# A change to a kernel

A Trainium2 kernel in Tile. Each change is traced through the code before it is run; then its result is given, and at the end why.

## The inputs

From the reference program:

~~~python
D_MODEL = 2048
BATCH = 1
SEQ = 256
DEPTH = 1
D_MIX = D_MODEL
HEAD_DIM = 64
NSA_HEADS = 16
NSA_KV_GROUPS = 2
NSA_REP = NSA_HEADS // NSA_KV_GROUPS
NSA_WIDTH = NSA_HEADS * HEAD_DIM
KV_WIDTH = NSA_KV_GROUPS * HEAD_DIM
CMP_BLOCK = 32
CMP_STRIDE = 16
CMP_HIDDEN = 256
SEL_BLOCK = 64
SEL_TOPK = 16
WINDOW = 512
Q_BLOCK = 128
FORCED_SCORE = 1.0e4
SSM_WIDTH = D_MIX - NSA_WIDTH
SSM_HEADDIM = 64
SSM_HEADS = SSM_WIDTH // SSM_HEADDIM
SSM_GROUPS = 4
SSM_REP = SSM_HEADS // SSM_GROUPS
SSM_STATE = 128
CONV_WIDTH = 4
CHUNK = 256
XBC_WIDTH = SSM_WIDTH + 2 * SSM_GROUPS * SSM_STATE
ROPE_THETA = 500000.0
ROT_DIM = HEAD_DIM // 4
N_EXPERT_GROUPS = 4
EXPERTS_PER_GROUP = 8
N_EXPERTS = N_EXPERT_GROUPS * EXPERTS_PER_GROUP
EXPERT_TOPK = 2
D_EXPERT = 512
MOE_BLOCK = 128
DEEPNORM_ALPHA = (2 * DEPTH) ** 0.25
DEEPNORM_BETA = (8 * DEPTH) ** -0.25
NORM_EPS = 1e-5
PROJ_WIDTHS = (NSA_WIDTH, 6 * KV_WIDTH, 3 * NSA_HEADS, SSM_WIDTH, XBC_WIDTH, SSM_HEADS)
~~~

The reference program's inputs, by name, type and shape:

~~~text
x: float32 [1, 256, 2048]
positions: int32 [1, 256]
w_in: float32 [1, 2048, 4928]
cmp_k_pe: float32 [1, 32, 64]
cmp_k_w1: float32 [1, 2048, 256]
cmp_k_b1: float32 [1, 256]
cmp_k_w2: float32 [1, 256, 64]
cmp_v_pe: float32 [1, 32, 64]
cmp_v_w1: float32 [1, 2048, 256]
cmp_v_b1: float32 [1, 256]
cmp_v_w2: float32 [1, 256, 64]
conv_w: float32 [1, 4, 1, 2048]
conv_b: float32 [1, 2048]
dt_bias: float32 [1, 16]
a_log: float32 [1, 16]
d_skip: float32 [1, 16]
ssm_norm_w: float32 [1, 1024]
w_out: float32 [1, 2048, 2048]
ln1_g: float32 [1, 2048]
ln1_b: float32 [1, 2048]
w_router_group: float32 [1, 2048, 4]
b_router_group: float32 [1, 4]
w_router_expert: float32 [1, 2048, 32]
b_router_expert: float32 [1, 32]
w_gate: float32 [1, 32, 2048, 512]
w_up: float32 [1, 32, 2048, 512]
w_down: float32 [1, 32, 512, 2048]
ln2_g: float32 [1, 2048]
ln2_b: float32 [1, 2048]
~~~

## The kernel

This version passes the check below. Parts that the changes do not touch are left out, as marked.

~~~python
import math
from contextlib import ExitStack
import numpy as np
import concourse.bass as bass
import concourse.tile as tile
from concourse import mybir
from concourse._compat import with_exitstack
F32 = mybir.dt.float32
F32R = mybir.dt.float32r
BF16 = mybir.dt.bfloat16
I32 = mybir.dt.int32
AF = mybir.ActivationFunctionType
OP = mybir.AluOpType
X = mybir.AxisListType.X
PSUM = bass.MemoryType.PSUM
P = 128
T = 256
D = 2048
KT = D // P
NEG = -1.0e30
ALPHA = 2.0 ** 0.25
EPS = 1e-5
TINY = float(np.finfo(np.float32).tiny)
INV_FREQ = (np.float32(500000.0) ** (-np.arange(0, 16, 2, dtype=np.float32) / np.float32(16))).astype(np.float32)
TWO_PI_1 = 6.28125
TWO_PI_2 = float(np.float32(2 * math.pi - 6.28125))
TWO_PI_3 = float(np.float32(2 * math.pi - 6.28125 - float(np.float32(2 * math.pi - 6.28125))))
MAGIC = 12582912.0
NE = 32
CAP = 64
FE = 512
NBLK = 7
RAW = (0, 1, 2, 3)
SPLIT = ((4, 5), (6, 7), (8, 9))
XT_HI, XT_LO = (10, 11), (12, 13)
QS = (14, 15)
KS = 16
YN_HI, YN_LO = 17, 18
XBC = (19, 20)
XTOK = (19, 20)
EARLY, CMP = 16, 19
CW1 = ((14, 15), (17, 18))
KHL, QHL = 20, (17, 20)
DXS, U2, ZS = 14, 15, 16
YS_HI, YS_LO = 10, 11
ACC = (12, 13)
HP = (10, 11)
RT = 19
XGS = 19
RING = (20, 14, 16, 15, 21, 22, 23, 17, 18, 0, 1, 2, 3, 8, 9, 4, 5, 6, 7) + ACC
WORK = 23
CHUNKS = ["a", "kv", "q0", "q1", "x0", "x1", "x2", "x3", "z0", "z1"]
COLUMNS = [("conv_w", 64), ("conv_b", 16), ("ssm_norm_w", 8), ("cmp_k_b1", 2), ("cmp_v_b1", 2),
           ("cmp_k_pe", 16), ("cmp_v_pe", 16), ("ln1_g", 16), ("ln1_b", 16)]
def bcast_rows(ap, n=P):
    return bass.AP(tensor=ap.tensor, offset=ap.offset, ap=[[0, n]] + [list(d) for d in ap.ap])
@with_exitstack
def block_kernel(ctx: ExitStack, tc: tile.TileContext, I: dict, out: bass.AP):
    nc = tc.nc
    pe, dve, act, pool = nc.tensor, nc.vector, nc.scalar, nc.gpsimd
    consts = ctx.enter_context(tc.tile_pool(name="consts", bufs=1))
    big = ctx.enter_context(tc.tile_pool(name="big", bufs=1))
    ps = ctx.enter_context(tc.tile_pool(name="ps", bufs=1, space=PSUM))
    ctx.enter_context(tc.manual_schedule())
    BANKS = {"acc": 3, "s": 2, "t": 2, "o": 1}
    def bank(tag, name, dt=F32):
        return ps.tile([P, 512], dt, name=name, tag=tag, bufs=BANKS[tag])
    extra = {}
    def slot(i, name, dt=F32):
        if i > 20:
            return extra[0].tile([P, 2048], dt, name=name, tag=f"s{i}")
        return big.tile([P, 2048], dt, name=name, tag=f"s{i}")
    def f(ap):
        return ap.bitcast(F32)
    x_raw = [slot(XTOK[h], f"xraw{h}") for h in range(2)]
    def load_x(c):
        nc.sync.dma_start(x_raw[c // 2][:, 1024 * (c % 2):1024 * (c % 2) + 1024], I["x_t"][c])
    early = slot(EARLY, "early")
    ident = consts.tile([P, P], F32, name="ident")
    dve.memset(ident, 1.0)
    pool.affine_select(ident, ident, pattern=[[1, P]], compare_op=OP.is_equal, fill=0.0, base=0,
                       channel_multiplier=-1)
    fctx = ExitStack()
    fr = fctx.enter_context(tc.tile_pool(name="front", bufs=1))
    wk = fctx.enter_context(tc.tile_pool(name="fwork", bufs=2))
    pos_i = fr.tile([P, 2], I32, name="pos_i")
    nc.scalar.dma_start(pos_i, I["positions"][0].rearrange("(a p) -> p a", p=P))
    posc_i = fr.tile([16, 1], I32, name="posc_i")
    dve.memset(posc_i, 0)
    pa = I["positions"]
    nc.scalar.dma_start(posc_i[0:15, :], bass.AP(tensor=pa.tensor, offset=pa.offset + 31, ap=[[16, 15], [1, 1]]))
    heads = fr.tile([P, 48], F32, name="heads")
    dtb, nega, dsk = [heads[:, 16 * j:16 * j + 16] for j in range(3)]
    columns = fr.tile([P, 284], F32, name="columns")
    pcol, cw2v = columns[:, :156], columns[:, 156:].rearrange("p (k c) -> p k c", k=2)
    off, at = {}, 0
    for n, r in COLUMNS:
        off[n] = at
        at += r
    def load_small():
        nc.scalar.dma_start(heads, bcast_rows(I["heads"]))
        nc.scalar.dma_start(columns, I["columns"])
    def load_small2():
        nc.sync.dma_start(ln1.rearrange("p j k -> p (j k)"), I["ln1_pk"])
    identb = fr.tile([P, P], BF16, name="identb")
    identr = fr.tile([P, P], F32R, name="identr")
    maskb = fr.tile([P, P], BF16, name="maskb")
    dve.memset(maskb, 0.0)
    pool.affine_select(maskb, maskb, pattern=[[-1, P]], compare_op=OP.is_ge, fill=NEG, base=0,
                       channel_multiplier=1)
    sel = early[:, 1568:1696].rearrange("p (j c) -> p j c", j=2)
    dve.memset(sel, 1.0)
    for j in range(2):
        pool.affine_select(sel[:, j], sel[:, j], pattern=[[-2, 64]], compare_op=OP.is_equal, fill=0.0, base=-j,
                           channel_multiplier=1)
    tri = fr.tile([P, T], F32, name="tri")
    dve.memset(tri, 1.0)
    pool.affine_select(tri, tri, pattern=[[1, T]], compare_op=OP.is_ge, fill=0.0, base=0,
                       channel_multiplier=-1)
    cm01 = fr.tile([P, 2, 16], F32, name="cm01")
    dve.memset(cm01, 1.0)
    pool.affine_select(cm01, cm01, pattern=[[P, 2], [-16, 16]], compare_op=OP.is_ge, fill=0.0, base=-31,
                       channel_multiplier=1)
    blockm = fr.tile([P, 8], F32, name="blockm")
    dve.memset(blockm, 1.0)
    pool.affine_select(blockm, blockm, pattern=[[-16, 8]], compare_op=OP.is_ge, fill=0.0, base=0,
                       channel_multiplier=1)
    pool.affine_select(blockm, blockm, pattern=[[16, 8]], compare_op=OP.is_ge, fill=0.0, base=15,
                       channel_multiplier=-1)
    oh2 = early[:64, 1408:1440].rearrange("p (j c) -> p j c", j=2)
    dve.memset(oh2, 1.0)
    for j in range(2):
        pool.affine_select(oh2[:, j], oh2[:, j], pattern=[[-1, 16]], compare_op=OP.is_equal, fill=0.0, base=-32 * j,
                           channel_multiplier=1)
    psel2 = early[:, 1280:1408].rearrange("p (j v c) -> p j v c", j=2, v=2)
    dve.memset(psel2, 1.0)
    for j in range(2):
        pool.affine_select(psel2[:, j], psel2[:, j], pattern=[[-64, 2], [-1, 32]], compare_op=OP.is_equal, fill=0.0,
                           base=-32 * j, channel_multiplier=1)
    psel = early[:, 1696:1760].rearrange("p (v c) -> p v c", v=2)
    dve.tensor_add(psel, psel2[:, 0], psel2[:, 1])
    ones = consts.tile([P, P], F32, name="ones")
    dve.memset(ones, 1.0)
    onesb = consts.tile([P, P], BF16, name="onesb")
    dve.memset(onesb, 1.0)
    strictb = consts.tile([P, P], BF16, name="strictb")
    dve.memset(strictb, 1.0)
    pool.affine_select(strictb, strictb, pattern=[[1, P]], compare_op=OP.is_gt, fill=0.0, base=0,
                       channel_multiplier=-1)
    epsc = consts.tile([P, 1], F32, name="epsc")
    dve.memset(epsc, EPS)
    slots = consts.tile([P, P], F32, name="slots")
    pool.iota(slots, pattern=[[1, P]], base=1, channel_multiplier=0, allow_small_or_imprecise_dtypes=True)
    desc = consts.tile([P, NE], F32, name="desc")
    pool.iota(desc, pattern=[[-1, NE]], base=NE, channel_multiplier=0, allow_small_or_imprecise_dtypes=True)
    bi = consts.tile([P, 8], F32, name="bi")
    pool.iota(bi, pattern=[[1, 8]], base=0, channel_multiplier=0, allow_small_or_imprecise_dtypes=True)
    ln1 = consts.tile([P, 2, KT], F32, name="ln1")
    dve.tensor_copy(identb, ident)
    dve.tensor_copy(identr, ident)
    cmneg = fr.tile([P, 2, 16], F32, name="cmneg")
    dve.tensor_scalar(cmneg, cm01, -1.0, -NEG, op0=OP.add, op1=OP.mult)
    ohr = fr.tile([64, 16], F32R, name="ohr")
    dve.tensor_add(ohr, oh2[:, 0], oh2[:, 1])
    pieces = [(n, 320 if n == "a" else 512, k4) for n in CHUNKS for k4 in range(4)]
    pieces += [(f"o{h}{c}", 512, 2 * h + k4) for h in range(2) for c in range(4) for k4 in range(2)]
    NP = len(pieces)
    raws, splits = {}, {}
    def load(i):
        if i >= NP:
            return
        n, w, k4 = pieces[i]
        t = slot(RAW[i % 4], f"raw{i}")[:, :4 * w]
        nc.sync.dma_start(t, I["w_a"][i] if n == "a" else I["w_dense"][i - 4])
        raws[i] = t.rearrange("p (k c) -> p k c", k=4)
    def split(i, half=None):
        if i >= NP:
            return
        n, w, k4 = pieces[i]
        if half != 1:
            hi = slot(SPLIT[i % 3][0], "w_hi", F32R).rearrange("p (k c) -> p k c", k=4)
            lo = slot(SPLIT[i % 3][1], "w_lo", F32R).rearrange("p (k c) -> p k c", k=4)
            splits[i] = hi, lo
        hi, lo = splits[i]
        for eng, ks in ((dve, slice(0, 2)), (pool if i > 3 else dve, slice(2, 4)))[0 if half is None else half:None if half is None else half + 1]:
# ... lines 186 to 195 left out
    def split_x(c):
        raw = x_raw[c // 2].rearrange("p (k t) -> p k t", t=T)
        for j in range(2):
            k = slice(4 * (c % 2) + 2 * j, 4 * (c % 2) + 2 * j + 2)
            hi = xh[c // 2][:, k]
            act.copy(hi, raw[:, k])
            dve.tensor_tensor(xl[c // 2][:, k], raw[:, k], f(hi), op=OP.subtract)
    cw1 = []
    def load_cw1(j):
        kv, h = j // 2, j % 2
        if h == 0:
            cw1.append([])
        t = slot(CW1[kv][h], "cw1")
        nc.sync.dma_start(t, I["cmp_w1"][j])
        cw1[kv].append(t.rearrange("p (k c) -> p k c", c=256))
    cs = fr.tile([P, 2, 2, 8], F32, name="cs")
    csc = fr.tile([16, 1, 2, 8], F32, name="csc")
    def rope_table(tab, pos, n, cols, name):
        pf = fr.tile([n, cols, 1], F32, name=name + "_pf")
        dve.tensor_copy(pf[:, :, 0], pos)
        ang = wk.tile([n, cols, 2, 8], F32, name=name + "_ang", tag="qrt")
        for j in range(8):
            dve.tensor_scalar(ang[:, :, :, j], pf.to_broadcast([n, cols, 2]), float(INV_FREQ[j]), None, op0=OP.mult)
        k = wk.tile([n, cols, 2, 8], F32, name=name + "_k", tag="qrs")
# ... lines 220 to 230 left out
    def rope(dst, src, cos, sin, tmp):
        x1, x2 = src[..., 0:8], src[..., 8:16]
        dve.tensor_mul(tmp[..., 0:8], x2, sin)
        dve.tensor_mul(tmp[..., 8:16], x1, sin)
        dve.tensor_mul(dst[..., 0:8], x1, cos)
        dve.tensor_mul(dst[..., 8:16], x2, cos)
        dve.tensor_sub(dst[..., 0:8], dst[..., 0:8], tmp[..., 0:8])
        dve.tensor_add(dst[..., 8:16], dst[..., 8:16], tmp[..., 8:16])
    pacc = {}
    yh, yl = {}, {}
    def xk(tl, kt):
        return tl[kt // 8][:, kt % 8]
    def mm(i):
# ... lines 244 to 251 left out
        if n[0] in "xz":
            for j in range(4):
# ... lines 254 to 257 left out
                for k in range(4):
                    kt = 4 * k4 + k
                    pe.matmul(dst, hi[:, k, s], xk(xh, kt), start=(first and k == 0 and j % 2 == 0), stop=False,
                              skip_group_check=True)
                    pe.matmul(dst, hi[:, k, s], xk(xl, kt), start=False, stop=False, skip_group_check=True)
                    pe.matmul(dst, lo[:, k, s], xk(xh, kt), start=False, stop=(last and k == 3),
                              skip_group_check=True)
        else:
# ... lines 266 to 268 left out
            for c, a in [(c, a) for c in cuts for a in range(2)]:
# ... lines 270 to 273 left out
                for k in range(4):
# ... lines 275 to 278 left out
                    else:
                        th, tl = xk(xh, kt)[:, s], xk(xl, kt)[:, s]
                    pe.matmul(dst, th, hi[:, k, c], start=(first and k == 0), stop=False, skip_group_check=True)
                    pe.matmul(dst, tl, hi[:, k, c], start=False, stop=False, skip_group_check=True)
                    pe.matmul(dst, th, lo[:, k, c], start=False, stop=(last and k == 3), skip_group_check=True)
                if i == NP - 1:
                    final_sums(c, a, pb[a][:, c])
        if last and i < NP - 1:
            evac(n, 1, pacc.pop(n)[1])
    def half_done(i, n, last):
        split(i + 2, 1)
        if last and i < NP - 1:
            evac(n, 0, pacc[n][0])
        for fn, args in mid.get(i, []):
            fn(*args)
    cmp_ = {}
    gates = fr.tile([P, 2, 16, 3], F32, name="gates")
    dt = fr.tile([P, 2, 16], F32, name="dt")
    v_sb = fr.tile([P, 2, 2, P], F32, name="v_sb")
# ... lines 298 to 300 left out
    acc = {}
    stats = consts.tile([P, 2, 8, 6], F32, name="stats")
    def conv(q4, b, p):
        cw0, cb0 = off["conv_w"], off["conv_b"]
        col = lambda r, ct: pcol[:, r + ct:r + ct + 1]
        cts = [4 * q4 + 2 * b + j for j in range(2)]
        src = [p[:, j * T:(j + 1) * T] for j in range(2)]
        dst = [xbc[q4 // 2][:, ct % 8] for ct in cts]
        for j in range(2):
            act.activation(dst[j], src[j], AF.Identity, scale=col(cw0 + 48, cts[j]), bias=col(cb0, cts[j]))
        for s in (1, 2, 3):
            for j in range(2):
                dve.scalar_tensor_tensor(dst[j][:, s:], src[j][:, :T - s], col(cw0 + 16 * (3 - s), cts[j]),
                                         dst[j][:, s:], op0=OP.mult, op1=OP.add)
    def evac_q(n, a, pq):
        p = pq.rearrange("p (h d) -> p h d", d=64)
        if a == 0:
            qhl[n] = slot(QHL[int(n[1])], "qhl", F32R).rearrange("p (a h u d) -> p a h u d", a=2, h=8, u=2)
        qr = wk.tile([P, 8, 64], F32, name="qr", tag="w2")
        act.activation(qr, p, AF.Copy, scale=0.125)
        tmp = wk.tile([P, 8, 16], F32, name="qrt")
        src = wk.tile([P, 8, 16], F32, name="qrs")
        dve.tensor_scalar(src, p[:, :, 0:16], 0.125, None, op0=OP.mult)
        rope(qr, src, cs[:, a, 0:1, :].to_broadcast([P, 8, 8]), cs[:, a, 1:2, :].to_broadcast([P, 8, 8]), tmp)
        qrs[n, a] = qr
    def split_q(n, a):
        qr, qh = qrs.pop((n, a)), qhl[n][:, a]
        act.copy(qh[:, :, 0], qr)
        dve.tensor_tensor(qh[:, :, 1], qr, f(qh[:, :, 0]), op=OP.subtract)
    def evac(n, a, pb):
# ... lines 331 to 337 left out
        elif n == "kv":
# ... lines 339 to 342 left out
            kr = wk.tile([P, 2, 2, 64], F32, name="kr", tag="w2")
            act.copy(kr, pk)
            dve.tensor_copy(v_sb[:, a], p[:, :, 1, :])
            tmp = wk.tile([P, 2, 2, 16], F32, name="krt", tag="qrt")
# ... lines 347 to 374 left out
    def final_sums(cut, a, p):
        h = cut.start // 256
        v = acc[a][:, 1536 + cut.start:1536 + cut.stop]
        dve.tensor_add(v, v, p)
        if h == 1 and a == 0:
            for b in range(2):
                sums_t(3, b, (0, 1))
        dve.bn_stats(stats[:, a, 6 + h], v)
    dta = fr.tile([P, 2, 16], F32, name="dta")
    nacs = fr.tile([P, 2, 16], F32, name="nacs")
    acr = fr.tile([64, T], F32R, name="acr")
    def gates_dt():
# ... lines 387 to 390 left out
        dneg = fr.tile([P, 2, 16], F32, name="dneg")
# ... lines 392 to 401 left out
    def decay_sums():
        p = bank("t", "p_acs")
        pa_ = p[:, :32].rearrange("p (a h) -> p a h", a=2)
        pe.matmul(pa_[:, 0], tri[:, :P], dta[:, 0], start=True, stop=True)
        pe.matmul(pa_[:, 1], ones, dta[:, 0], start=True, stop=False)
        pe.matmul(pa_[:, 1], tri[:, :P], dta[:, 1], start=False, stop=True)
        dve.tensor_copy(nacs, pa_)
        pat = bank("t", "p_act")[:16, :T]
        pe.matmul(pat, dta[:, 0], tri, start=True, stop=False)
        pe.matmul(pat[:, P:], dta[:, 1], tri[:, :P], start=False, stop=True)
        zero = wk.tile([64, T], F32, name="zero", tag="w1")
        dve.memset(zero, 0.0)
# ... lines 414 to 417 left out
    kcr = fr.tile([P, 2, 2, 16], F32R, name="kcr")
# ... lines 419 to 436 left out
    def cmp_hidden():
        ph = bank("t", "p_hid")[:, :256]
        for i in range(8):
            for kv in range(2):
                for j in range(2):
                    q = 32 * (2 * kv + j)
                    pe.matmul(ph[q:q + 32], kb[kv][:, 2 * i + j].rearrange("p g c -> p (g c)"),
                              cw1[kv][i // 4][:, (2 * i + j) % 8], start=(i == 0), stop=(i == 7),
                              skip_group_check=True)
        hs = wk.tile([P, 256], F32, name="hs", tag="w1")
        act.copy(hs, ph)
        cmp_[1] = hs
    def cmp_gelu():
# ... lines 450 to 454 left out
        for kv in range(2):
            b0 = off["cmp_k_b1" if kv == 0 else "cmp_v_b1"]
            ht = fr.tile([P, 2, 2, 16], F32, name=f"hidT{kv}")
# ... lines 458 to 462 left out
    def cmp_keys():
# ... lines 464 to 470 left out
        tmpc = fr.tile([16, 2, 16], F32, name="kct")
# ... lines 472 to 475 left out
    def cmp_keys_t():
        kc2 = cmp_[2]
        pkt = bank("t", "p_kct")[:, :32].rearrange("p (g c) -> p g c", g=2)
        for g in range(2):
            pe.transpose(pkt[:, g], kc2[:, g].rearrange("p u d -> p (u d)"), ident[:16, :16])
        dve.tensor_copy(kcr[:, :, 0], pkt)
        dve.tensor_tensor(kcr[:, :, 1], pkt, f(kcr[:, :, 0]), op=OP.subtract)
    vcb, pcT = {}, {}
    def cmp_values_rep(g):
        vcb["rep"] = wk.tile([P, 2, 8, 16], F32, name="rep", tag="w1")
        dve.tensor_copy(vcb["rep"], hidT[1][:, :, g, None, :].to_broadcast([P, 2, 8, 16]))
    def cmp_values(g):
        rep = vcb.pop("rep")
        vcb[g] = fr.tile([P, 8, 64], F32, name=f"vcb{g}")
        pvc = bank("t", "p_vc")[:, :64]
        for m in range(2):
            pe.matmul(pvc, rep[:, m].rearrange("p r c -> p (r c)"), cw2v[:, m], start=(m == 0), stop=(m == 1))
        dve.tensor_tensor(vcb[g], pvc[:, None, :].to_broadcast([P, 8, 64]),
                          blockm[:, :, None].to_broadcast([P, 8, 64]), op=OP.mult)
    ks_ = {}
    qs = {}
    def keys_t(a):
        if a == 0:
            ks_[0] = slot(KS, "kst", F32R).rearrange("p (h y g t) -> p h y g t", h=2, y=2, g=2)
        for h in range(2):
            pt = bank("t", "p_kt", F32R)
            for j in range(4):
                pe.transpose(pt[:, j * P:(j + 1) * P], khl[0][:, a, h, j].rearrange("p u d -> p (u d)"), identr)
            (act.copy if h else dve.tensor_copy)(
                ks_[0][:, h, :, :, a * P:(a + 1) * P], f(pt).rearrange("p (y g t) -> p y g t", y=2, g=2))
    def queries_t(half, a):
        if a == 0:
            qs[half] = slot(QS[half], f"qs{half}", F32R).rearrange("p (h t) -> p h t", t=T)
        for j in range(2):
            pt = bank("t", "p_qt", F32R)
            for h in range(4):
                pe.transpose(pt[:, h * P:(h + 1) * P], qhl[f"q{half}"][:, a, 4 * j + h].rearrange("p u d -> p (u d)"),
                             identr)
            (act.copy if j else dve.tensor_copy)(
                qs[half][:, 4 * j:4 * j + 4, a * P:(a + 1) * P], f(pt).rearrange("p (h t) -> p h t", h=4))
    def cmp_scores(g):
        for a in range(2):
            psc = bank("t", "p_sc")[:, :256].rearrange("p (h u c) -> p h u c", h=8, u=2)
            for h in range(8):
                pe.matmul(psc[:, h], qs[g][:, h, a * P:(a + 1) * P], kcr[:, g].rearrange("p u c -> p (u c)"),
                          start=True, stop=True)
            sc = wk.tile([P, 8, 16], F32, name="sc")
            dve.tensor_tensor(sc, psc[:, :, 0], cmneg[:, a, None, :].to_broadcast([P, 8, 16]), op=OP.add)
            dve.tensor_tensor(sc, sc, psc[:, :, 1], op=OP.add)
            scs[g, a] = sc
    def cmp_softmax(g, a):
        sc = scs[g, a]
        mx = wk.tile([P, 8], F32, name="scm")
# ... lines 529 to 532 left out
        sm = wk.tile([P, 8], F32, name="scs")
# ... lines 534 to 539 left out
    def cmp_probs_t(g):
        pt = bank("t", "p_pct")
        for a in range(2):
            pe.transpose(pt[:, a * P:(a + 1) * P], scs[g, a].rearrange("p h c -> p (h c)"), ident)
        pcT[g] = fr.tile([P, T], F32, name="pcT")
        act.copy(pcT[g], pt[:, :T])
    PR, PT = {}, {}
    def scores(h):
        g, hh = h // 8, h % 8
        pr = wk.tile([P, 2, 2, T], F32, name="pr")
        nm = wk.tile([P, 2, 2], F32, name="nm")
        sm = wk.tile([P, 2, 2], F32, name="sm")
        for a in (1, 0):
            nk = P * (a + 1)
            pS = bank("s", "p_s").rearrange("p (y t) -> p y t", y=2)
            for u in range(2):
                pe.matmul(pS[:, :, :nk], qs[g][:, hh, a * P:(a + 1) * P], ks_[0][:, u, :, g, :nk], start=(u == 0),
                          stop=False)
            pe.matmul(pS[:, :, nk - P:nk], identb, maskb[:, None, :].to_broadcast([P, 2, P]), start=False, stop=True)
            dve.reduce_max(nm[:, a], pS[:, :, :nk], axis=X, negate=True)
            for y in range(2):
# ... lines 561 to 569 left out
    def probs_t(h):
        pr = PR.pop(h)
        PT[h] = wk.tile([P, 2, 384], F32, name="pT")
        for y in range(2):
            pt = bank("t", "p_pt")[:, :384]
            pe.transpose(pt[:, 0:P], pr[:, 0, y, 0:P], ident)
            pe.transpose(pt[:, P:2 * P], pr[:, 1, y, 0:P], ident)
            pe.transpose(pt[:, 2 * P:3 * P], pr[:, 1, y, P:2 * P], ident)
            (act.copy if y else dve.tensor_copy)(PT[h][:, y], pt)
    def heads_out(hp):
# ... lines 580 to 584 left out
        for y in range(2):
            for u in range(2):
                pe.matmul(po[64 * u:64 * u + 64, :], v_sb[:, 0, y, 64 * g:64 * g + 64], PT[2 * hp + u][:, y, 0:256],
                          start=(y == 0), stop=False, skip_group_check=True)
            for u in range(2):
                pe.matmul(po[64 * u:64 * u + 64, P:], v_sb[:, 1, y, 64 * g:64 * g + 64],
                          PT[2 * hp + u][:, y, 256:384], start=False, stop=False, skip_group_check=True)
        pe.matmul(po, vcb[g][:, 2 * hq:2 * hq + 2].rearrange("p h d -> p (h d)"), pcT[g], start=False, stop=True,
                  skip_group_check=True)
        act.copy(yh["0"][:, hp], po)
        dve.tensor_tensor(yl["0"][:, hp], po, f(yh["0"][:, hp]), op=OP.subtract)
    ssm = {}
    def xbc_silu(h):
        v = xbc[h].rearrange("p c t -> p (c t)")
        act.activation(v, v, AF.Silu)
    def xs_t(j, a):
        if j == 0 and a == 0:
            ssm["dxs"] = slot(DXS, "dxs").rearrange("p (a h d) -> p a h d", a=2, d=64)
        pt = bank("t", "p_xs")
        for i in range(4):
            pe.transpose(pt[:, i * P:(i + 1) * P], xbc[0][:, 4 * j + i, a * P:(a + 1) * P], ident)
        dve.tensor_tensor(ssm["dxs"][:, a, 8 * j:8 * j + 8], pt.rearrange("p (h d) -> p h d", d=64),
                          dt[:, a, 8 * j:8 * j + 8, None].to_broadcast([P, 8, 64]), op=OP.mult)
    def decays(i):
        g = i // 2
        if i % 2 == 0:
# ... lines 611 to 613 left out
            cbm = wk.tile([P, 384], F32, name="cbm", tag="pT")
# ... lines 615 to 621 left out
        dc = wk.tile([P, 2, 384], F32, name="dc", tag="pr")
# ... lines 623 to 630 left out
    def heads_y(i):
# ... lines 632 to 634 left out
        py = bank("o", "p_y")[:, :T]
        for u in range(2):
            pe.matmul(py[64 * u:64 * u + 64, :], dxs[:, 0, 2 * i + u], dc[:, u, :T], start=True, stop=False,
                      skip_group_check=True)
        for u in range(2):
            pe.matmul(py[64 * u:64 * u + 64, P:], dxs[:, 1, 2 * i + u], dc[:, u, T:], start=False, stop=True,
                      skip_group_check=True)
        for u in range(2):
# ... lines 643 to 645 left out
    def z_silu(h):
        z = zs_[0][:, 4 * h:4 * h + 4].rearrange("p c t -> p (c t)")
        act.activation(z, z, AF.Silu)
    def gate_z(g):
        u = ssm["u2"][:, 2 * g:2 * g + 2]
        dve.tensor_mul(u, u, zs_[0][:, 2 * g:2 * g + 2])
    def norm_squares(g):
        u2 = ssm["u2"]
        if g == 0:
            yh["1"] = slot(YS_HI, "ys_hi", F32R).rearrange("p (c t) -> p c t", t=T)
            yl["1"] = slot(YS_LO, "ys_lo", F32R).rearrange("p (c t) -> p c t", t=T)
        ssm["sq", g] = wk.tile([P, 2, T], F32, name="sq", tag="w2")
        act.activation(ssm["sq", g], u2[:, 2 * g:2 * g + 2], AF.Square)
    def norm_var(g):
        sq = ssm.pop(("sq", g))
        pv = bank("t", "p_var")[:, :T]
        for n in range(2):
            pe.matmul(pv, ones, sq[:, n], start=(n == 0), stop=(n == 1))
        rs = wk.tile([P, T], F32, name="rs", tag="w1")
        act.activation(rs, pv, AF.Sqrt, scale=1.0 / 256.0, bias=epsc)
        ssm["rs", g] = rs
    def group_norm(g):
        u2 = ssm["u2"]
        rs = ssm.pop(("rs", g))
        dve.reciprocal(rs, rs)
        nw0 = off["ssm_norm_w"]
        for i in (2 * g, 2 * g + 1):
            dve.scalar_tensor_tensor(u2[:, i], u2[:, i], pcol[:, nw0 + i:nw0 + i + 1], rs, op0=OP.mult, op1=OP.mult)
    def norm_split(g):
        s = slice(2 * g, 2 * g + 2)
        act.copy(yh["1"][:, s], ssm["u2"][:, s])
        dve.tensor_tensor(yl["1"][:, s], ssm["u2"][:, s], f(yh["1"][:, s]), op=OP.subtract)
    def reload_x():
        for a in range(2):
            acc[a] = slot(ACC[a], f"acc{a}")
            nc.sync.dma_start(acc[a], I["x"][a * P:(a + 1) * P])
    rt = {}
    def load_router():
        t = slot(RT, "rt")
        rt["w"] = t[:, :576].rearrange("p (k c) -> p k c", c=36)
        rt["lts"] = t[:, 1744:2000]
        rt["at"] = [t[:, 576 + 512 * j:1088 + 512 * j].rearrange("p (k t) -> p k t", k=4) for j in range(2)]
        rt["bw"] = t[:, 1976:2048].rearrange("p (v c) -> p v c", v=2)
        rt["cw"] = t[:, 1672:1744].rearrange("p (v c) -> p v c", v=2)
        rt["b"] = t[:, 1600:1636]
        rt["sel"] = t[:, 1636:1672]
        nc.sync.dma_start(t[:, :576], I["w_router"])
        nc.sync.dma_start(rt["b"], bcast_rows(I["b_router"]))
    def router_weights():
        tmp = wk.tile([P, KT, 36], F32, name="rtt", tag="pr")
        dve.tensor_add(rt["sel"], ident[:, 0:36], ident[:, 64:100])
        pool.tensor_tensor(tmp, rt["w"], pcol[:, 140:156, None].to_broadcast([P, KT, 36]), op=OP.mult)
        dve.tensor_reduce(rt["bw"][:, 1], tmp.rearrange("p k c -> p c k"), axis=X, op=OP.add)
        pool.tensor_tensor(rt["w"], rt["w"], pcol[:, 124:140, None].to_broadcast([P, KT, 36]), op=OP.mult)
        dve.tensor_reduce(rt["bw"][:, 0], rt["w"].rearrange("p k c -> p c k"), axis=X, op=OP.add)
    def router_sums():
        pw = bank("t", "p_rw")[:, :72]
        pe.matmul(pw, ones, rt["bw"].rearrange("p v c -> p (v c)"), start=True, stop=True)
        dve.tensor_scalar(rt["cw"][:, 0], pw[:, :36], -1.0, None, op0=OP.mult)
        dve.tensor_tensor(rt["cw"][:, 1], pw[:, 36:], rt["b"], op=OP.add)
    def sums_t(c, a, ks=(0, 1, 2, 3)):
        pt = bank("t", "p_at")
        for k in ks:
            pe.transpose(pt[:, k * P:(k + 1) * P], acc[a][:, c * 512 + k * P:c * 512 + (k + 1) * P], ident)
        s = slice(ks[0], ks[-1] + 1)
        act.copy(rt["at"][a][:, s], pt.rearrange("p (k t) -> p k t", k=4)[:, s])
    def router(c, a, ks):
        for k in ks:
            pe.matmul(rt["lg"][:, a], rt["at"][a][:, k], rt["w"][:, 4 * c + k], start=False, stop=(k == 3),
                      skip_group_check=True)
    def router_t(c):
        if c == 0:
            rt["lt"] = bank("s", "p_lt")[:, :T]
        for k2, a, u in [(k2, a, u) for k2 in (0, 2) for a in range(2) for u in range(2)]:
            k = k2 + u
            pe.matmul(rt["lt"][64 * u:64 * u + 36, a * P:(a + 1) * P], rt["w"][:, 4 * c + k], rt["at"][a][:, k],
                      start=(c == 0 and k < 2 and a == 0), stop=(c == 2 and k > 1), skip_group_check=True)
    def router_back():
        lt = rt["lts"]
        dve.memset(lt, 0.0)
        for u in range(2):
            r = slice(64 * u, 64 * u + 36)
            (act.copy if u else dve.tensor_copy)(lt[r], rt["lt"][r])
    def router_sum():
        rt["lg"] = bank("s", "p_lg")[:, :72].rearrange("p (a c) -> p a c", a=2)
        for a in range(2):
            pe.matmul(rt["lg"][:, a], rt["lts"][:, a * P:(a + 1) * P], rt["sel"], start=(a == 0), stop=False,
                      skip_group_check=True)
    fill, mid = {}, {}
    def at_mid(i, fn, *args):
        mid.setdefault(i, []).append((fn, args))
    def at_piece(i, fn, *args):
        fill.setdefault(i, []).append((fn, args))
    at_mid(0, split_x, 2)
    at_mid(1, split_x, 3)
    at_piece(2, rope_table, cs, pos_i, P, 2, "cs")
    at_piece(3, rope_table, csc, posc_i, 16, 1, "csc")
    at_piece(4, cmp_blocks, 0)
    at_piece(5, cmp_blocks, 1)
    at_piece(5, gates_dt)
    for j in range(4):
        at_piece(3 + j, load_cw1, j)
    at_piece(7, load_small2)
    at_mid(8, decay_sums)
    at_mid(10, cmp_hidden)
    at_piece(10, cmp_gelu)
    at_piece(11, keys_t, 0)
    at_piece(11, cmp_values_rep, 0)
    at_mid(12, cmp_keys)
    at_mid(12, cmp_values, 0)
    at_mid(12, cmp_values_rep, 1)
    at_piece(12, keys_t, 1)
    at_piece(11, split_q, "q0", 0)
    at_mid(12, split_q, "q0", 1)
    at_piece(12, queries_t, 0, 0)
    at_mid(14, cmp_keys_t)
    at_mid(14, cmp_values, 1)
    at_piece(13, queries_t, 0, 1)
    at_mid(15, cmp_scores, 0)
    at_piece(15, split_q, "q1", 0)
    at_mid(16, split_q, "q1", 1)
    at_mid(16, cmp_softmax, 0, 0)
    at_mid(17, cmp_softmax, 0, 1)
    at_mid(18, cmp_probs_t, 0)
    at_mid(19, queries_t, 1, 0)
    at_mid(20, queries_t, 1, 1)
    at_mid(21, cmp_scores, 1)
    at_mid(22, cmp_softmax, 1, 0)
    at_mid(23, cmp_softmax, 1, 1)
    for h in range(16):
        at_piece(16 + h, probs_t, h)
        if h % 2:
            at_piece(17 + h, heads_out, h // 2)
    at_mid(25, cmp_probs_t, 1)
    for h in range(16):
        at_piece(14 + h, scores, h)
    at_mid(25, xbc_silu, 0)
    at_mid(32, xbc_silu, 1)
    for j in range(2):
        for a in range(2):
            at_mid((28, 29, 30, 32)[2 * j + a], xs_t, j, a)
    for i in range(8):
        at_piece(34 + i, decays, i)
        at_piece(36 + i, heads_y, i)
    at_piece(39, reload_x)
    at_mid(37, z_silu, 0)
    at_mid(41, z_silu, 1)
    for g in range(4):
        at_piece((39, 40, 42, 43)[g], gate_z, g)
        at_piece(41 + g, norm_squares, g)
        at_mid(43 + g, norm_var, g)
        at_piece(43 + g, group_norm, g)
        at_mid(45 + g if g < 3 else 47, norm_split, g)
    at_piece(44, load_router)
    at_piece(46, router_weights)
    at_mid(48, router_sums)
    for c in range(3):
        for a in range(2):
            at_mid(50 + 2 * c, sums_t, c, a)
        at_piece(50 + 2 * c, router_t, c)
    at_piece(54, router_back)
    at_mid(55, router_sum)
    wgate, wup, wdown, wdown_last = I["w_gate"], I["w_up"], I["w_down"], I["w_down_last"]
    LASTP = NE // 2 - 1
    DOWN = [(c, 512 * c, 512) for c in range(4)]
    DOWN_LAST = [(c // 2, 256 * c, 256) for c in range(8)]
    GU = [(k, 4) for k in range(0, KT, 4)], [(k, 2) for k in range(0, KT, 2)]
    items = []
    for pr in range(NE // 2):
        gu = [(nm, src, 2 * pr + u, q) for nm, src in (("g", wgate), ("u", wup)) for q in GU[pr == LASTP] for u in range(2)]
        dn = [("d", wdown, 2 * pr + u, (lo, w)) for c, lo, w in (DOWN_LAST if pr == LASTP else DOWN) for u in range(2)]
        items += gu[:14] + dn[:5] + gu[14:] + dn[5:] if pr == 0 else gu + dn
        if pr == LASTP - 2:
            items.append(("row", None, -1, None))
    ring = {"next": 0, "tiles": {}, "free": list(RING)}
    def second(i):
        return items[i][2] == 2 * LASTP + 1
    def ring_load(n=1):
        for i in range(ring["next"], min(ring["next"] + n, len(items))):
            nm, src, e, q = items[i]
            if second(i):
                at, t = ring["open"]
            else:
                at = ring["free"].pop(0)
                t = slot(at, "w" + nm)
                ring["open"] = at, t
            ring["next"] = i + 1
            ring["tiles"][nm, e, q] = t, at
            if nm == "row":
                nc.sync.dma_start(t[:8, :512], I["ln2_rows"])
                continue
            if e // 2 == LASTP:
                t = t[:, 1024 * (e % 2):1024 * (e % 2) + 1024]
            if nm == "d":
                lo, w = q
                nc.sync.dma_start(t, src[e, lo // 512] if w == 512 else wdown_last[e - 2 * LASTP, lo // w])
                t = t.rearrange("p (f d) -> p f d", f=4)
            else:
                nc.sync.dma_start(t, src[e, q[0] // 4][:, q[0] % 4 * FE:(q[0] % 4 + q[1]) * FE])
                t = t.rearrange("p (k f) -> p k f", f=FE)
            ring["tiles"][nm, e, q] = t, at
    def ring_take(*key):
        t, at = ring["tiles"].pop(key)
        shared = any(o == at for _, o in ring["tiles"].values())
        if at not in ACC and at != WORK and not shared:
            ring["free"].append(at)
        return t
    def ring_fill():
        while ring["next"] < len(items) and (ring["free"] or second(ring["next"])):
            ring_load()
    split_x(0)
    split(0)
    load_small()
    split_x(1)
    split(1)
    for i in range(NP):
        split(i + 2, 0)
        mm(i)
        for fn, args in fill.get(i, []):
            fn(*args)
        if i == 44:
            ring_load(3)
        if i == 48:
            fctx.close()
            extra[0] = ctx.enter_context(tc.tile_pool(name="extra", bufs=1))
            mo = ctx.enter_context(tc.tile_pool(name="moe", bufs=1))
            mw = ctx.enter_context(tc.tile_pool(name="mwork", bufs=1))
            gb1 = mo.tile([8, 512], F32, name="gb1", tag="gb1")
            nc.sync.dma_start(gb1, I["ln1_rows"])
            descf = mo.tile([P, NE], F32, name="descf")
            dve.tensor_scalar(descf, desc, 1.0 / 64.0, None, op0=OP.mult)
            ring_load(6)
    ring_load(len(RING) - 11)
    hpm = {a: slot(HP[a], f"hp{a}").rearrange("p (k q) -> p k q", q=P) for a in range(2)}
    def norm_stats(st, name):
        mv = mo.tile([P, 2, 2], F32, name="mv" + name)
        for a in range(2):
            dve.bn_aggr(mv[:, a], st[:, a])
        rstd = mo.tile([P, 2], F32, name="rstd" + name)
        act.activation(rstd, mv[:, :, 1], AF.Sqrt, bias=epsc)
        dve.reciprocal(rstd, rstd)
        nmr = mo.tile([P, 2], F32, name="nmr" + name)
        return mv[:, :, 0], rstd, nmr
    lg = mo.tile([P, 2, 36], F32, name="lg")
    sums_t(3, 0, (2, 3))
    router(3, 0, (0, 1))
    sums_t(3, 1, (2, 3))
    router(3, 1, (0, 1))
    mean, rstd, nmr = norm_stats(stats, "1")
    alid = mo.tile([8, 8], F32, name="alid")
    dve.tensor_scalar(alid, ident[:8, :8], ALPHA, None, op0=OP.mult)
    for a in range(2):
        router(3, a, (2, 3))
    hv = [hpm[a].rearrange("p k q -> p q k") for a in range(2)]
    av = [acc[a].rearrange("p (q k) -> p q k", k=KT) for a in range(2)]
    for a in range(2):
        dve.scalar_tensor_tensor(lg[:, a], rt["cw"][:, 0], mean[:, a:a + 1], rt["lg"][:, a], op0=OP.mult, op1=OP.add)
    for a in range(2):
        dve.scalar_tensor_tensor(lg[:, a], lg[:, a], rstd[:, a:a + 1], rt["cw"][:, 1], op0=OP.mult, op1=OP.add)
    dve.scalar_tensor_tensor(nmr, mean, -1.0, rstd, op0=OP.mult, op1=OP.mult)
    for c in range(4):
        for a in range(2):
            act.activation(hv[a][:, :, 4 * c:4 * c + 4], av[a][:, :, 4 * c:4 * c + 4], AF.Identity,
                           scale=rstd[:, a:a + 1], bias=nmr[:, a:a + 1])
    RES = {}
    def res_rows(j, tag="acc"):
        RES[j] = bank(tag, "p_row")
        pe.matmul(RES[j], alid[:, j:j + 1].to_broadcast([8, P]), gb1, start=True, stop=True)
    FIRST = (0, 1)
    for j in FIRST:
        res_rows(j)
    def residual(j, a):
        c = j % 4
        v = acc[a][:, 512 * c:512 * c + 512]
        if j < 4:
            t = v if c in FIRST else bank("acc", "p_rt")
            dve.tensor_tensor(t.rearrange("p (q k) -> p q k", k=KT), hv[a][:, 32 * c:32 * c + 32],
                              RES[j].rearrange("p (q k) -> p q k", k=KT), op=OP.mult)
            if c not in FIRST:
                dve.tensor_add(v, v, t)
        else:
            dve.tensor_tensor(v, v, RES[j], op=OP.add)
    def small_t(name, shape, dt_=F32):
        return mo.tile([P] + list(shape), dt_, name=name)
    mg = small_t("mg", [2])
    dve.reduce_max(mg, lg[:, :, 0:4], axis=X)
    key4 = small_t("key4", [2, 4])
    for a in range(2):
        dve.scalar_tensor_tensor(key4[:, a], lg[:, a, 0:4], mg[:, a:a + 1], desc[:, :4], op0=OP.is_equal, op1=OP.mult)
    kg = small_t("kg", [2])
    dve.reduce_max(kg, key4, axis=X)
    dve.tensor_tensor(key4, key4, kg[:, :, None].to_broadcast([P, 2, 4]), op=OP.not_equal)
    el = small_t("el", [2, NE])
    for a in range(2):
        dve.scalar_tensor_tensor(el[:, a].rearrange("p (g e) -> p g e", g=4), key4[:, a, :, None].to_broadcast([P, 4, 8]),
                                 NEG, lg[:, a, 4:36].rearrange("p (g e) -> p g e", g=4), op0=OP.mult, op1=OP.add)
    top = small_t("top", [2, 8])
    key = small_t("key", [2, NE])
    topk = small_t("topk", [2, 8])
    Mb = small_t("Mb", [2, NE], BF16)
    for a in range(2):
        dve.max(top[:, a], el[:, a])
    for a in range(2):
        dve.scalar_tensor_tensor(key[:, a], el[:, a], top[:, a, 1:2], descf, op0=OP.is_ge, op1=OP.mult)
    for a in range(2):
        dve.scalar_tensor_tensor(key[:, a], el[:, a], top[:, a, 1:2], key[:, a], op0=OP.is_gt, op1=OP.add)
    for a in range(2):
# ... lines 953 to 956 left out
    pe.matmul(prk[:, 0], strictb, Mb[:, 0], start=True, stop=True)
    pe.matmul(prk[:, 1], onesb, Mb[:, 0], start=True, stop=False)
    pe.matmul(prk[:, 1], strictb, Mb[:, 1], start=False, stop=True)
    pe.matmul(prk[:, 2], onesb, Mb[:, 0], start=True, stop=False)
    pe.matmul(prk[:, 2], onesb, Mb[:, 1], start=False, stop=True)
    R = small_t("R", [2, NE])
    dve.scalar_tensor_tensor(R, prk[:, 0:2], 1.0, Mb, op0=OP.add, op1=OP.mult)
    SEL, SW = {}, {}
    def one_hots(pr):
        S = mw.tile([P, 2, P], F32, name="S", bufs=2)
        dve.tensor_tensor(S.rearrange("p a (u s) -> p a u s", u=2), slots[:, None, None, :CAP].to_broadcast([P, 2, 2, CAP]),
                          R[:, :, 2 * pr:2 * pr + 2, None].to_broadcast([P, 2, 2, CAP]), op=OP.is_equal)
        SEL[pr] = S
    def gather(dst, S, c, tags=("t",)):
        pgs = [bank(t, "p_g") for t in tags]
        at = lambda k: pgs[k * len(tags) // 4][:, k * P:(k + 1) * P]
        for k in range(4):
            for a in range(2):
                pe.matmul(at(k), hpm[a][:, 4 * c + k], S[:, a], start=(a == 0), stop=(a == 1))
        for k in range(4):
            kk = 4 * c + k
            if c % 2:
                act.activation(dst[:, kk], at(k), AF.Identity, scale=ln1[:, 0, kk:kk + 1], bias=ln1[:, 1, kk:kk + 1])
            else:
                dve.tensor_scalar(dst[:, kk], at(k), ln1[:, 0, kk:kk + 1], ln1[:, 1, kk:kk + 1], op0=OP.mult, op1=OP.add)
    def weights_t(pr):
        S = SEL.pop(pr)
# ... lines 984 to 989 left out
        swT = mw.tile([P, T], F32R, name="swT")
        wsl = mw.tile([P, 1], F32, name="wsl")
# ... lines 992 to 995 left out
    def weighted(py, wsl, i):
        w = py.shape[-1]
        hi, lo = [WK[0][:, 512 * j:512 * j + w] for j in (i % 2, 2 + i % 2)]
        act.activation(hi, py, AF.Copy, scale=wsl)
        dve.scalar_tensor_tensor(lo, py, wsl, f(hi), op0=OP.mult, op1=OP.subtract)
        return hi, lo
    def combine(swT, ys, lo, w, fin=None, init=False):
        s = slice(lo, lo + w)
        for a in range(2):
# ... lines 1005 to 1014 left out
    def sums_first(lo, w):
        pcs = [bank("acc", "p_co")[:, :w] for _ in range(2)]
        for a in range(2):
            pe.matmul(pcs[a], ident, acc[a][:, lo:lo + w], start=True, stop=False)
        return pcs
    def combine_last(pcs, swT, ys, lo, w):
        for y, part in enumerate(ys):
            for a in range(2):
                pe.matmul(pcs[a], swT[:, a * P:(a + 1) * P], part, start=False, stop=(y == 1))
        for a in range(2):
            dve.bn_stats(st2[:, a, lo // 256], pcs[a])
            act.copy(acc[a][:, lo:lo + w], pcs[a])
    def hidden(pg, pu, xg):
        am, aT = xg[:, 8:12].rearrange("p k s -> p (k s)"), xg[:, 12:16]
        act.activation(am, pg, AF.Silu)
        dve.tensor_mul(am, am, pu)
        yield
        pt = bank("o", "p_ht")
        for q in range(4):
            pe.transpose(pt[:, q * P:(q + 1) * P], am[:, q::4], ident)
        act.copy(aT, pt.rearrange("p (q s) -> p q s", q=4))
        yield aT
    WK = {}
# ... lines 1038 to 1089 left out
    def split_rows2():
        raw = ring_take("row", -1, None)[:8, :512]
        gb["rows"] = mo.tile([64, 512], F32R, name="gb2", tag="gb1")
        gb["one"] = mo.tile([64, 8], F32R, name="one2")
        dve.memset(f(gb["rows"]), 0.0)
        dve.tensor_add(gb["one"], ident[:64, 0:8], ident[:64, 32:40])
        act.copy(gb["rows"][:8], raw)
        dve.tensor_tensor(gb["rows"][32:40], raw, f(gb["rows"][:8]), op=OP.subtract)
    def rows2(j):
        if j % 4 == 0:
            gb[j // 4] = slot(ring["free"].pop(0), f"row{j // 4}")
        p = bank("acc", "p_row")
        pe.matmul(p, gb["one"][:40, j:j + 1].to_broadcast([40, P]), gb["rows"][:40], start=True, stop=True)
        act.copy(gb[j // 4][:, 512 * (j % 4):512 * (j % 4) + 512], p)
    st2 = mo.tile([P, 2, 8, 6], F32, name="st2")
# ... lines 1105 to 1119 left out
    for pr in range(NE // 2):
# ... lines 1121 to 1142 left out
        if pr == 0:
            for a in range(2):
                acc[a] = slot(ACC[a], f"sum{a}")
            for j in FIRST:
                for a in range(2):
# ... lines 1148 to 1158 left out
                              stop=(q == 3), skip_group_check=True)
            ring_fill()
            ys = weighted(py, SW[pr][1], i)
            if late:
                combine(*late)
            if pr < LASTP and c in (0, 3):
                gather(xg, SEL[pr + 1], 2 + (c == 3))
            late = (SW[pr][0], ys, lo, w, pr == LASTP, pr == 0 and c not in FIRST)
        if pr < LASTP:
            combine(*late)
        else:
            combine_last(sums_first(*late[2:4]), *late[:4])
        SW.pop(pr)
    OVER = ring["free"][:4]
    nblk = nc.values_load(tabi[0:1, 8:9], min_val=0, max_val=NBLK)
    ov = mw
    with tc.For_i(0, nblk, 1) as b:
        e = nc.values_load(tabi[0:1, bass.ds(b, 1)], engines=[mybir.EngineType.SP], min_val=0, max_val=NE - 1)
        indb = ov.tile([P, NE], F32, name="indb")
        dve.tensor_copy(indb, ind[:, bass.ds(b, 1), :].rearrange("p o e -> p (o e)"))
        baseb = ov.tile([P, 1], F32, name="baseb")
        dve.tensor_copy(baseb, base[:, bass.ds(b, 1)])
        S = ov.tile([P, 2, P], F32, name="oS", tag="S", bufs=2)
        rs = ov.tile([P, 2, 2], F32, name="ors")
        for a in range(2):
            t1 = ov.tile([P, NE], F32, name="ot1")
            dve.tensor_mul(t1, R[:, a], indb)
            dve.reduce_sum(rs[:, a, 0:1], t1, axis=X)
            dve.tensor_sub(rs[:, a, 0:1], rs[:, a, 0:1], baseb)
            dve.tensor_mul(t1, wt[:, a], indb)
            dve.reduce_sum(rs[:, a, 1:2], t1, axis=X)
            dve.tensor_scalar(S[:, a], slots, rs[:, a, 0:1], None, op0=OP.is_equal)
        xg = slot(XGS, "oxg").rearrange("p (k s) -> p k s", s=P)
        for c in range(4):
            gather(xg, S, c)
        pt = bank("o", "p_sw")
        for a in range(2):
            pe.transpose(pt[:, a * P:(a + 1) * P], S[:, a], ident)
        for a in range(2):
            pe.matmul(pt[:, T:T + 1], S[:, a], rs[:, a, 1:2], start=(a == 0), stop=(a == 1), skip_group_check=True)
        swT = ov.tile([P, T], F32R, name="oswT", tag="swT")
        wsl = ov.tile([P, 1], F32, name="owsl", tag="wsl")
        act.copy(swT, pt[:, :T])
        act.copy(wsl, pt[:, T:T + 1])
        pg, pu = bank("s", "p_gate"), bank("s", "p_up")
        n = 0
        for src, pp in ((wgate, pg), (wup, pu)):
            for q in range(4):
                t = slot(OVER[n % 4], "w_o")
                n += 1
                nc.sync.dma_start(t, src[bass.ds(e, 1), q].rearrange("o p x -> p (o x)"))
                t = t.rearrange("p (k f) -> p k f", f=FE)
                for k in range(4):
                    kk = 4 * q + k
                    pe.matmul(pp, xg[:, kk], t[:, k], start=(kk == 0), stop=(kk == KT - 1))
        hid = hidden(pg, pu, slot(XGS, "oam").rearrange("p (k s) -> p k s", s=P))
        next(hid)
        aT = next(hid)
        for c in range(4):
            t = slot(OVER[n % 4], "w_o")
            n += 1
            nc.sync.dma_start(t, wdown[bass.ds(e, 1), c].rearrange("o p x -> p (o x)"))
            t = t.rearrange("p (f d) -> p f d", f=4)
            py = bank("acc", "p_dn")
            for q in range(4):
                pe.matmul(py, aT[:, q], t[:, q], start=(q == 0), stop=(q == 3))
            ys = weighted(py, wsl, c)
            combine(swT, ys, 512 * c, 512, True)
    mean, rstd, nmr = norm_stats(st2, "2")
    dve.scalar_tensor_tensor(nmr, mean, -1.0, rstd, op0=OP.mult, op1=OP.mult)
    units = [(a, slice(c * 512, (c + 1) * 512)) for a in range(2) for c in range(4)]
    def normed(i):
        a, s = units[i]
        act.activation(acc[a][:, s], acc[a][:, s], AF.Identity, scale=rstd[:, a:a + 1], bias=nmr[:, a:a + 1])
    def scaled(i):
        a, s = units[i]
        v = acc[a][:, s]
        if i % 2 == 0:
            dve.scalar_tensor_tensor(v, v, mean[:, a:a + 1], gb[0][:, s], op0=OP.subtract, op1=OP.mult)
        else:
            dve.tensor_mul(v, v, gb[0][:, s])
    def shifted(i):
        a, s = units[i]
        v = acc[a][:, s]
        if i % 2 == 0:
            dve.scalar_tensor_tensor(v, v, rstd[:, a:a + 1], gb[1][:, s], op0=OP.mult, op1=OP.add)
        else:
            pool.tensor_tensor(v, v, gb[1][:, s], op=OP.add)
    def store(i):
        a, s = units[i]
        nc.sync.dma_start(out[0][a * P:(a + 1) * P, s], acc[a][:, s])
    for i in (1, 3, 5, 7):
        normed(i)
    for fn, i in ((scaled, 0), (shifted, 0), (scaled, 1), (shifted, 1), (scaled, 3), (shifted, 3), (scaled, 2), (scaled, 5),
                  (shifted, 5), (shifted, 2), (scaled, 7), (shifted, 7), (scaled, 4), (shifted, 4), (scaled, 6),
                  (shifted, 6)):
        fn(i)
    for i in (0, 1, 3, 2, 5, 4, 7, 6):
        store(i)
_INS = ['x', 'positions', 'w_in', 'cmp_k_pe', 'cmp_k_w1', 'cmp_k_b1', 'cmp_k_w2', 'cmp_v_pe', 'cmp_v_w1',
        'cmp_v_b1', 'cmp_v_w2', 'conv_w', 'conv_b', 'dt_bias', 'a_log', 'd_skip', 'ssm_norm_w', 'w_out', 'ln1_g',
        'ln1_b', 'w_router_group', 'b_router_group', 'w_router_expert', 'b_router_expert', 'w_gate', 'w_up',
        'w_down', 'ln2_g', 'ln2_b']
def _laid_out(inputs):
    v = {name: np.asarray(inputs[name]) for name in _INS}
    flat = lambda name: v[name].reshape(-1)
    rows = lambda m: m.reshape(-1, 4, P, m.shape[1]).transpose(0, 2, 1, 3).reshape(-1, P, 4 * m.shape[1])
    w_in, w_out, x = v["w_in"][0], v["w_out"][0], v["x"][0]
    a = {"x": x, "positions": v["positions"], "x_t": rows(np.ascontiguousarray(x.T))}
    a["w_a"] = rows(np.concatenate([w_in[:, 1024:1280], w_in[:, 1792:1840], w_in[:, 4912:4928]], axis=1))
    at = {"kv": 1280, "q0": 0, "q1": 512, "z0": 1840, "z1": 2352}
    at.update({f"x{j}": 2864 + 512 * j for j in range(4)})
    dense = [rows(w_in[:, at[n]:at[n] + 512]) for n in CHUNKS[1:]]
    dense += [rows(w_out[1024 * h:1024 * h + 1024, 512 * c:512 * c + 512]) for h in range(2) for c in range(4)]
    a["w_dense"] = np.concatenate(dense)
    k_tiles = lambda m: m.reshape(-1, P, m.shape[1]).transpose(1, 0, 2).reshape(P, -1)
    a["cmp_w1"] = np.stack([k_tiles(v[n][0][1024 * h:1024 * h + 1024]) for n in ("cmp_k_w1", "cmp_v_w1") for h in range(2)])
    a["cmp_w2"] = k_tiles(v["cmp_k_w2"][0])
    cols = np.concatenate([flat(n) for n, _ in COLUMNS]).reshape(-1, P).T
    a["columns"] = np.concatenate([cols, k_tiles(v["cmp_v_w2"][0])], axis=1)
    a["heads"] = np.concatenate([flat("dt_bias"), flat("a_log"), flat("d_skip")])
    a["w_router"] = k_tiles(np.concatenate([v["w_router_group"][0], v["w_router_expert"][0]], axis=1))
    a["b_router"] = np.concatenate([flat("b_router_group"), flat("b_router_expert")])
    a["ln1_pk"] = np.concatenate([flat("ln1_g").reshape(P, KT), flat("ln1_b").reshape(P, KT)], axis=1)
    a["ln1_rows"] = np.concatenate([flat("ln1_g"), flat("ln1_b")]).reshape(8, 512)
    a["ln2_rows"] = np.concatenate([flat("ln2_g"), flat("ln2_b")]).reshape(8, 512)
    for name in ("w_gate", "w_up"):
        a[name] = v[name][0].reshape(NE, P, 4, 4 * FE).transpose(0, 2, 1, 3)
    down = v["w_down"][0].reshape(NE, P, 4, D)
    cut = lambda m, n: m.reshape(len(m), P, 4, n, D // n).transpose(0, 3, 1, 2, 4).reshape(len(m), n, P, -1)
    a["w_down"], a["w_down_last"] = cut(down, 4), cut(down[-2:], 8)
    return {name: np.ascontiguousarray(m) for name, m in a.items()}
def kernel(**inputs):
    import concourse.bacc as bacc
    from concourse.bass_utils import run_bass_kernel_spmd
    nc = bacc.Bacc("TRN2", target_bir_lowering=False, num_devices=1)
    arrays, aps = {}, {}
    for name, a in _laid_out(inputs).items():
        arrays["in_" + name] = a
        aps[name] = nc.dram_tensor("in_" + name, a.shape, mybir.dt.from_np(a.dtype), kind="ExternalInput").ap()
    out = nc.dram_tensor("out", (1, T, D), F32, kind="ExternalOutput").ap()
    with tile.TileContext(nc) as tc:
        block_kernel(tc, aps, out)
    r = run_bass_kernel_spmd(nc, [arrays], core_ids=[0])
    return r.results[0]["out"]
~~~

## The check

Each version is built for the chip and then run in the instruction-level simulator with its race detector on. The run must end, and the outputs must be finite and agree with the reference within bounds. A version can fail by a data race, a semaphore race, a deadlock, NaN or inf, wrong values, a read of memory that it has not written, or a refusal by the build. The simulator fills memory that was never written with NaN and refuses most reads of bytes that still belong to an earlier tile. Tile gives a tile its slot at its first write; tiles of one tag take their slots in the order in which the code first writes them, while other ready work may be reordered; a deadlock over slots is found when the kernel is built.

## Change 1, to the kernel above

~~~diff
--- before.py
+++ after.py
@@ -47,7 +47,7 @@
 HP = (10, 11)
 RT = 19
 XGS = 19
-RING = (20, 14, 16, 15, 21, 22, 23, 17, 18, 0, 1, 2, 3, 8, 9, 4, 5, 6, 7) + ACC
+RING = (20, 14, 16, 15, 21, 22, 23, 24, 25, 17, 18, 0, 1, 2, 3, 8, 9, 4, 5, 6, 7) + ACC
 WORK = 23
 CHUNKS = ["a", "kv", "q0", "q1", "x0", "x1", "x2", "x3", "z0", "z1"]
 COLUMNS = [("conv_w", 64), ("conv_b", 16), ("ssm_norm_w", 8), ("cmp_k_b1", 2), ("cmp_v_b1", 2),
@@ -814,7 +814,8 @@
     for pr in range(NE // 2):
         gu = [(nm, src, 2 * pr + u, q) for nm, src in (("g", wgate), ("u", wup)) for q in GU[pr == LASTP] for u in range(2)]
         dn = [("d", wdown, 2 * pr + u, (lo, w)) for c, lo, w in (DOWN_LAST if pr == LASTP else DOWN) for u in range(2)]
-        items += gu[:14] + dn[:5] + gu[14:] + dn[5:] if pr == 0 else gu + dn
+        early_dn = len(RING) - len(ACC) - 14
+        items += gu[:14] + dn[:early_dn] + gu[14:] + dn[early_dn:] if pr == 0 else gu + dn
         if pr == LASTP - 2:
             items.append(("row", None, -1, None))
     ring = {"next": 0, "tiles": {}, "free": list(RING)}
@@ -1291,7 +1292,7 @@
 def kernel(**inputs):
     import concourse.bacc as bacc
     from concourse.bass_utils import run_bass_kernel_spmd
-    nc = bacc.Bacc("TRN2", target_bir_lowering=False, num_devices=1)
+    nc = bacc.Bacc("TRN2", target_bir_lowering=False, num_devices=1, dynamic_dma_scratch_size=1024)
     arrays, aps = {}, {}
     for name, a in _laid_out(inputs).items():
         arrays["in_" + name] = a
~~~

### Trace

1. The hunks in order.
 - `RING` gains 24 and 25 after 23, so its length goes from 21 to 23. Both are above 20, so `slot` takes them from `extra[0]` under tags s24 and s25, 8192 bytes per partition each.
 - `early_dn = len(RING) - len(ACC) - 14` replaces the constant 5 in the item order of pair 0.
 - `Bacc(...)` gets `dynamic_dma_scratch_size=1024`. This touches the SBUF carveout only.

2. Does the count of early loads still match? The calls are `ring_load(3)` at i=44, `ring_load(6)` at i=48 and `ring_load(len(RING) - 11)`.
 - Before: 3+6+10=19. After: 3+6+12=21. Both equal len(RING) minus the two ACC slots.
 - i=44 takes 20, 14, 16. i=48 takes 15, 21, 22, 23, 24, 25. The last call takes 17, 18, 0, 1, 2, 3, 8, 9, 4, 5, 6, 7.
 - `free` is then [12, 13], as before.

3. Are slots above 20 requested before their pool exists? `extra[0] = ctx.enter_context(...)` stands above `ring_load(6)` in the same `if i == 48` body. The three loads at i=44 use only big slots. Order is right.

4. Which items land in the ACC slots? For pair 0, `gu` has 2*4*2=16 items and `dn` has 8.
 - `early_dn` = 23-2-14 = 7, so items 0..13 are gu[:14], 14..20 are dn[:7], 21 and 22 are gu[14] and gu[15], and 23 is dn[7].
 - Items 21 and 22 pop 12 and 13, the same two up-projection tiles as before (then items 19 and 20). They are consumed before `acc[a] = slot(ACC[a], f"sum{a}")`. If a down tile had landed there, the sum tile would have met a live weight; the new expression prevents it.
 - dn[7] is (expert 1, c=3), the last down tile taken, and it goes into a slot freed by a gate tile.

5. Is WORK still safe? Index 6 of `RING` is 23 both before and after, so gu[6] (gate, q=3, expert 0) sits there. `ring_take` keeps 23 out of `free`, and the `WK` tile comes after that take. The binding line of `WK` is left out, but its slot and item are unchanged.

6. What do 24 and 25 overlay? They lie over the closed front/fwork region.
 - Users of that region: `pcol` last in `router_weights` (piece 46) and `group_norm` (46), `rs` at 46, and `gates`/`dt` earlier. After piece 48 the callbacks are `sums_t`, `router_t`, `router_back` and `router_sum`, which use `rt`, `acc`, `ident` and PSUM.
 - The DMAs into 24 and 25 wait on readers that stand earlier in the program, as 21..23 do. Could the in-order SP queue then close a cycle? Of the SP queue those readers need only loads that stand earlier, so no edge points back.

7. Slots 17 and 18 move from the load at i=48 to the one after the loop. Their last readers are `yh["0"]` and `yl["0"]`, in pieces 40..47. A later load is only later; the tiles' keys are taken in pair 0, after all of it.

8. Steady state: 23-2-1=20 circulating slots instead of 18.
 - Middle pair: 24 items of one slot each, refilled by `ring_fill` while `free` holds something. More slots only run further ahead.
 - Last pair: 16 gate/up pairs plus 8 down pairs, 24 slots in all. `second(i)` reuses `ring["open"]`, and u is innermost, so partners are adjacent.
 - The row item takes a slot of its own. `rows2` pops two slots. The loads run out no later than before, so `free` should be no emptier there, though the call site is left out.
 - `OVER = ring["free"][:4]` still gets four distinct slots, disjoint from gb, 19, 23, ACC and HP.

9. Space after i=48. Big: 21*8192=172032. Extra: 5*8192=40960. Sum 212992.
 - The Trainium skill (SBUF page) gives 224 KiB active with 16 KiB for descriptor scratch. With 1024 bytes reserved instead, 229376-1024-212992, about 15,200 bytes remain, against about 16,200 before.
 - consts: 512*3+256*2+32+128+32+128+384=2752.
 - Visible moe: gb1 2048, ind 1024, lg 288, st2 384, descf 128, el/key/R/wt 1024, Mb 128, small ones about 580, so about 5600.
 - mwork: S 2048, swT 1024, others about 352, so 3424.
 - Total is about 11780, leaving about 3400 for tiles in `block_table` and other lines left out. These are mostly [P,32]-sized by the visible style, but that is not proven.

10. Does anything need the scratch? The Trainium skill's DMA page ties it to SWDGE rings, and every printed DMA is `nc.sync` or `nc.scalar`, in the `For_i` body too. `pool` issues only affine_select, iota and tensor_tensor. The 1 KiB carveout is not exercised.

11. Weighing: slot counts, item order, ACC placement and pool lifetime all follow len(RING). The residual risk is a build refusal over space from unseen small tiles. The riskiest new access is the DMA into s24 and s25 over front memory, closed by `fctx.close()` after the last front reader with Tile's release waits. The forecast is a pass.

Verdict before the run: it passes the check (chance of passing: 84 in 100).

### Result

The version passed the check.

## Why change 1 passed

A near version deadlocked:

~~~text
DeadlockException: Deadlock detected!
Tile sum1_4498 (needed by I-4500, InstTensorTensor from kernel.py::922) is waiting for a slot of tag 's13' of pool 'big' (bufs=1); all of that tag's slots are held by wd_4311.
Tile p_dn_4547 (needed by I-4548, InstMatmult from kernel.py::1158) is waiting for a slot of tag 'acc' of pool 'ps' (bufs=3); all of that tag's slots are held by p_dn_4519, p_row_4248, p_row_4250.
Tile wu_4556 (needed by I-4557, InstDMACopy from kernel.py::844) is waiting for a slot of tag 's4' of pool 'big' (bufs=1); all of that tag's slots are held by wd_4199.
If the tiles on a line above must be live at the same time, raise bufs= for their tag or give some of them another tag.
[cut]
~~~

From that version to this one:

~~~diff
--- before.py
+++ after.py
@@ -48,5 +48,5 @@
 RT = 19
 XGS = 19
-RING = (20, 14, 16, 15, 21, 22, 23, 24, 17, 18, 0, 1, 2, 3, 8, 9, 4, 5, 6, 7) + ACC
+RING = (20, 14, 16, 15, 21, 22, 23, 24, 25, 17, 18, 0, 1, 2, 3, 8, 9, 4, 5, 6, 7) + ACC
 WORK = 23
 CHUNKS = ["a", "kv", "q0", "q1", "x0", "x1", "x2", "x3", "z0", "z1"]
@@ -815,5 +815,6 @@
         gu = [(nm, src, 2 * pr + u, q) for nm, src in (("g", wgate), ("u", wup)) for q in GU[pr == LASTP] for u in range(2)]
         dn = [("d", wdown, 2 * pr + u, (lo, w)) for c, lo, w in (DOWN_LAST if pr == LASTP else DOWN) for u in range(2)]
-        items += gu[:14] + dn[:5] + gu[14:] + dn[5:] if pr == 0 else gu + dn
+        early_dn = len(RING) - len(ACC) - 14
+        items += gu[:14] + dn[:early_dn] + gu[14:] + dn[early_dn:] if pr == 0 else gu + dn
         if pr == LASTP - 2:
             items.append(("row", None, -1, None))
~~~

The weak point is which weights land in slots 12 and 13, the tail of `RING`. `acc[a] = slot(ACC[a], f"sum{a}")` reclaims both at the start of pair 0's down phase, so each is safe when it holds a tile whose reads come earlier.

`RING` now has 23 entries. `early_dn` = 23 - 2 - 14 = 7, so items 0 to 20 fill the 21 other slots. Items 21 and 22, `gu[14]` and `gu[15]` (up projection), get 12 and 13. The passing kernel kept the same fit with 21 entries and a constant 5.

The near version had 22 entries and still `dn[:5]`. `gu[14]` went to slot 7, `gu[15]` to 12 and `dn[5]` (odd expert, c=2) to 13. The message agrees: `sum1_4498` waits for tag `s13`, held by `wd_4311`. That weight is freed only by a later down matmul. `p_dn_4547` waits for an `acc` bank while `p_row_4248` and `p_row_4250` hold two. Those rows are read by `residual`, whose write to `sum1` is the one waiting. The exact link between `wd_4311` and the waiting matmul is likely, since the loop is partly left out. The rule, that a tag has only its `bufs` slots and a tile waits while all of them are held, comes from the message. `early_dn` removes the cycle.

The trace in hindsight. The forecast was right. Step 4 decided it: items 21 and 22 are the up tiles, and it foresaw that a down tile in an ACC slot would meet the sum tile, which the near version then showed. The recount gives 19 and 21 preloads, 20 circulating slots, 212992 bytes of slots and about 15,200 left.

Step 5 rested on the left-out binding of `WK`. Step 8 judged `rows2` without its call site. Step 9 took `ind`, `wt` and other small tiles without printed shapes, and read 1024 as bytes per partition. The pass settles that the build has room and that the ring meets no slot cycle. It settles nothing about descriptor scratch on a chip (not run).

To carry over. When a slot list that preloads weights grows, recount which item lands in each slot that another tile later reclaims, and check that this item's last read comes before the reclaiming write.
